# Re-scheduled start-up phase (input transposes, parameter loads, first product) and re-spread depthwise-convolution taps across the attention steps

A Trainium2 kernel in raw Bass, reviewed for correctness before it was run.

## The reference

~~~python
import jax, jax.numpy as jnp
from jax import lax
import numpy as np
D_MODEL = 1024
BATCH = 1
SEQ = 512
DEPTH = 1
N_META = 16
N_HEADS = 16
HEAD_DIM = 64
D_ATTN = N_HEADS * HEAD_DIM
D_CONV = D_MODEL
CONV_WIDTH = 31
D_FF = 4 * D_MODEL
Q_BLOCK = 128
RMS_EPS = 1e-6
LN_EPS = 1e-5
PART_SIZES = [D_ATTN, D_ATTN, D_ATTN, N_HEADS, 2 * D_CONV, D_MODEL, D_MODEL]
PART_OFFSETS = [int(o) for o in np.cumsum([0] + PART_SIZES)]
N_IN = PART_OFFSETS[-1]
kernel_name = "fox_conformer_parallel_gated_hybrid"
def rms_norm(x, g):
    xf = x.astype(jnp.float32)
    y = xf * lax.rsqrt(jnp.mean(xf * xf, axis=-1, keepdims=True) + RMS_EPS)
    return (y * g.astype(jnp.float32)).astype(x.dtype)
def layer_norm(x, g, b):
    xf = x.astype(jnp.float32)
    mu = jnp.mean(xf, axis=-1, keepdims=True)
    xc = xf - mu
    var = jnp.mean(xc * xc, axis=-1, keepdims=True)
    y = xc * lax.rsqrt(var + LN_EPS) * g.astype(jnp.float32) + b.astype(jnp.float32)
    return y.astype(x.dtype)
def forgetting_attention(q, k, v, fg_logit):
    T = q.shape[1]
    scale = HEAD_DIM ** -0.5
    log_f = jax.nn.log_sigmoid(fg_logit.astype(jnp.float32))
    cum = jnp.transpose(jnp.cumsum(log_f, axis=1), (0, 2, 1))
    starts = [0] + list(range(N_META, T, Q_BLOCK))
    ends = starts[1:] + [T]
    outs = []
    for q0, q1 in zip(starts, ends):
        s = jnp.einsum('bqhd,bkhd->bhqk', q[:, q0:q1], k[:, :q1]).astype(jnp.float32) * scale
        s = s + cum[:, :, q0:q1, None] - cum[:, :, None, :q1]
        causal = jnp.arange(q0, q1)[:, None] >= jnp.arange(q1)[None, :]
        s = jnp.where(causal, s, -jnp.inf)
        p = jax.nn.softmax(s, axis=-1).astype(v.dtype)
        outs.append(jnp.einsum('bhqk,bkhd->bqhd', p, v[:, :q1]))
    return jnp.concatenate(outs, axis=1)
def causal_depthwise_conv(u, w, b):
    C = u.shape[-1]
    y = lax.conv_general_dilated(
        u, w[:, None, :].astype(u.dtype), window_strides=(1,),
        padding=((CONV_WIDTH - 1, 0),), dimension_numbers=('NWC', 'WIO', 'NWC'),
        feature_group_count=C)
    return y + b.astype(u.dtype)
def setup_inputs(seed: int = 0) -> dict:
    key = jax.random.key(seed)
    ks = jax.random.split(key, 20)
    nrm = lambda k, shape, fan_in: jax.random.normal(k, shape, jnp.float32) * (fan_in ** -0.5)
    gain = lambda k, shape: 1.0 + 0.02 * jax.random.normal(k, shape, jnp.float32)
    small = lambda k, shape: 0.02 * jax.random.normal(k, shape, jnp.float32)
    return {
        "x": jax.random.normal(ks[0], (BATCH, SEQ, D_MODEL), jnp.float32),
        "meta_tokens": jax.random.normal(ks[1], (N_META, D_MODEL), jnp.float32),
        "norm_mix_gain": gain(ks[2], (DEPTH, D_MODEL)),
        "w_in": nrm(ks[3], (DEPTH, D_MODEL, N_IN), D_MODEL),
        "b_forget": jax.random.uniform(ks[4], (DEPTH, N_HEADS), jnp.float32, 1.0, 6.0),
        "w_attn_out": nrm(ks[5], (DEPTH, D_ATTN, D_MODEL), D_ATTN),
        "b_glu": small(ks[6], (DEPTH, 2 * D_CONV)),
        "conv_dw_w": nrm(ks[7], (DEPTH, CONV_WIDTH, D_CONV), CONV_WIDTH),
        "conv_dw_b": small(ks[8], (DEPTH, D_CONV)),
        "conv_ln_gain": gain(ks[9], (DEPTH, D_CONV)),
        "conv_ln_bias": small(ks[10], (DEPTH, D_CONV)),
        "w_conv_out": nrm(ks[11], (DEPTH, D_CONV, D_MODEL), D_CONV),
        "b_conv_out": small(ks[12], (DEPTH, D_MODEL)),
        "w_out": nrm(ks[13], (DEPTH, D_MODEL, D_MODEL), D_MODEL),
        "norm_mlp_gain": gain(ks[14], (DEPTH, D_MODEL)),
        "w_mlp_up": nrm(ks[15], (DEPTH, D_MODEL, D_FF), D_MODEL),
        "w_mlp_down": nrm(ks[16], (DEPTH, D_FF, D_MODEL), D_FF),
        "final_norm_gain": gain(ks[17], (D_MODEL,)),
    }
def reference(x, meta_tokens, norm_mix_gain, w_in, b_forget, w_attn_out, b_glu,
              conv_dw_w, conv_dw_b, conv_ln_gain, conv_ln_bias, w_conv_out, b_conv_out,
              w_out, norm_mlp_gain, w_mlp_up, w_mlp_down, final_norm_gain):
    B = x.shape[0]
    meta = jnp.broadcast_to(meta_tokens[None].astype(x.dtype), (B, N_META, D_MODEL))
    h_res = jnp.concatenate([meta, x], axis=1)
    T = h_res.shape[1]
    o = PART_OFFSETS
    for l in range(DEPTH):
        hn = rms_norm(h_res, norm_mix_gain[l])
        w_l = w_in[l]
        part = lambda i: hn @ w_l[:, o[i]:o[i + 1]]
        q = part(0).reshape(B, T, N_HEADS, HEAD_DIM)
        k = part(1).reshape(B, T, N_HEADS, HEAD_DIM)
        v = part(2).reshape(B, T, N_HEADS, HEAD_DIM)
        fg = part(3) + b_forget[l]
        glu_in = part(4) + b_glu[l]
        gate_attn = jax.nn.sigmoid(part(5))
        gate_conv = jax.nn.sigmoid(part(6))
        a = forgetting_attention(q, k, v, fg).reshape(B, T, D_ATTN) @ w_attn_out[l]
        u = glu_in[..., :D_CONV] * jax.nn.sigmoid(glu_in[..., D_CONV:])
        c = causal_depthwise_conv(u, conv_dw_w[l], conv_dw_b[l])
        c = jax.nn.silu(layer_norm(c, conv_ln_gain[l], conv_ln_bias[l]))
        c = c @ w_conv_out[l] + b_conv_out[l]
        h_res = h_res + (gate_attn * a + gate_conv * c) @ w_out[l]
        hn = rms_norm(h_res, norm_mlp_gain[l])
        h_res = h_res + jnp.square(jax.nn.relu(hn @ w_mlp_up[l])) @ w_mlp_down[l]
    y = rms_norm(h_res, final_norm_gain)
    return y[:, N_META:]
_drawn_inputs = setup_inputs
def setup_inputs(seed=0):
    import zlib
    import numpy as np
    out = dict(_drawn_inputs(seed))
    spreads = {}
    factors = {'norm_mix_gain': 5.721,
     'b_glu': 7.921,
     'conv_dw_b': 14.712,
     'conv_ln_gain': 27.247,
     'conv_ln_bias': 27.649,
     'b_conv_out': 19.56,
     'norm_mlp_gain': 8.851,
     'final_norm_gain': 8.203}
    for name, (base, spread) in spreads.items():
        noise = np.random.default_rng([zlib.crc32(name.encode()), seed]).standard_normal(out[name].shape)
        drawn = base * np.exp(spread * noise) if base else spread * noise
        out[name] = __import__('jax').numpy.asarray(drawn.astype(out[name].dtype))
    for name, factor in factors.items():
        out[name] = (out[name] * factor).astype(out[name].dtype)
    return out
~~~

## The kernel before

This version passed the check below.

Parts that the change does not touch are left out, as marked.

~~~python
from contextlib import ExitStack
import concourse.bass as bass
from concourse import mybir
F32 = mybir.dt.float32
F32R = mybir.dt.float32r
ALU = mybir.AluOpType
ACT = mybir.ActivationFunctionType
AX_X = mybir.AxisListType.X
P = 128
D = 1024
KT = D // P
NT = 512
META = 16
T = NT + META
H = 16
HD = 64
PAIRS = H // 2
QT = NT // P
TAPS = 31
HALF = T // 2
FF = 4 * D
BLOCKS = FF // D
RMS_EPS = 1e-6
LN_EPS = 1e-5
MASKED = -1.0e30
O_Q, O_K, O_V, O_F = 0, D, 2 * D, 3 * D
O_GLU = O_F + H
O_GA = O_GLU + 2 * D
O_GC = O_GA + D
PAD = TAPS - 1 - META
UW = PAD + T
TAPS_EARLY = 7
TAPS_LATE = TAPS - TAPS_EARLY
RAW = 4
SPLIT = 2
N_F = 0
N_GLU = 1
N_PAIR = N_GLU + 2 * KT
N_GC = N_PAIR + 4 * PAIRS
N_AO = N_GC + KT
N_CO = N_AO + KT
N_WO = N_CO + KT
N_MLP = N_WO + KT
N_ALL = N_MLP + 2 * KT * BLOCKS
R_BGV = TAPS
R_BGS = TAPS + 1
R_CB = TAPS + 2
R_LG = TAPS + 3
R_LB = TAPS + 4
R_CO = TAPS + 5
R_G2 = TAPS + 6
NR = TAPS + 7
def build(nc, x, meta_tokens, norm_mix_gain, w_in, b_forget, w_attn_out, b_glu, conv_dw_w, conv_dw_b,
# ... lines 54 to 56 left out
    with ExitStack() as ctx:
        def sb(name, shape, dt=F32):
            return ctx.enter_context(nc.sbuf_tensor(name, shape, dt))
        def sem(name):
            return ctx.enter_context(nc.semaphore(name))
# ... lines 62 to 94 left out
        with ExitStack() as pairs_only:
            k_a, k_b, q_a, q_b = (pairs_only.enter_context(nc.sbuf_tensor(name, [P, 2, 2, width], F32R))
# ... lines 97 to 100 left out
        decay_dram = nc.dram_tensor("decay_dram", (2, H * T), F32R, kind="Internal").ap()
        pj = ctx.enter_context(nc.psum_tensor("pj", [P, 2, 1024], F32))
        pS = ctx.enter_context(nc.psum_tensor("pS", [P, 1024], F32))
        pTO = ctx.enter_context(nc.psum_tensor("pTO", [P, 1024], F32))
# ... lines 105 to 120 left out
        dec_rows = prob[0:H, :, :].bitcast(F32R)
        def count(k, it=None, per=0):
            return k if it is None else it * per + k
        def wait(eng, signal, k, it=None, per=0):
            if it is None and k <= 0:
                return
            assert k > 0
            eng.wait_ge(signal, count(k, it, per))
        def par(row, m):
            return prm[:, ds(m * NR + row, 1)]
        def feat(buf, m):
            return buf[:, ds(m * NT, NT)]
        def feat_in(buf, m):
            return buf[:, ds(m * T, NT)]
        def conv_gate(m):
            return u[:, ds(m * UW, NT)]
        AT = 512 - HALF
        def prod(c, width=NT):
            return pj[:, c % 2, AT:AT + T] if width == T else pj[:, c % 2, 0:NT]
        def y_psum(t):
            return (pS[:, :], pTO[:, :], pj[:, 0, :], pj[:, 1, :])[t]
        def in_cols(buf, t):
            view = buf[:, :].rearrange("p (m t) -> p m t", t=T)
            return view[:, :, 0:META] if t == QT else view[:, :, META + t * P:META + (t + 1) * P]
        def in_psum(t):
            if t == QT:
                return pS[:, 0:KT * META].rearrange("p (m t) -> p m t", t=META)
            return y_psum(t).rearrange("p (m t) -> p m t", t=P)
        def scores(q):
            nk = META + P * (q + 1)
            at = (0, 512, 0, AT)[q]
            return pS[:, at:at + nk]
        s_raw = [sem(f"s_raw{i}") for i in range(RAW)]
        s_hi = sem("s_hi")
# ... lines 155 to 242 left out
        def _(sp):
            def load(src, c, it=None, per=4):
                if it is not None or c >= RAW:
                    wait(sp, s_hi, c - RAW + 1, it, per)
                    wait(sp, s_lo, c - RAW + 1, it, per)
                sp.dma_start(raw[:, c % RAW, :].rearrange("p (k n) -> p k n", n=P), src).then_inc(s_raw[c % RAW], 16)
            def columns(w, col, rows=None):
                src = w[0][:, ds(col, P)] if rows is None else w[0][rows, ds(col, P)]
                return src.rearrange("(k p) n -> p k n", p=P)
            for t in range(QT):
                sp.dma_start(x_tok[:, t, :], x[0, t * P:(t + 1) * P, :]).then_inc(s_x[t], 16)
            load(columns(w_in, O_F), N_F)
            for c in range(3):
                load(columns(w_in, O_GLU + (1 - c % 2) * D + c // 2 * P), N_GLU + c)
            load(columns(w_in, O_GLU + P), N_GLU + 3)
            with sp.Fori(0, KT // 2 - 1) as it:
                for c in range(4):
                    load(columns(w_in, it * (2 * P) + (O_GLU + (1 - c % 2) * D + (c // 2 + 2) * P)),
# ... lines 261 to 267 left out
            for first, w in ((N_AO, w_attn_out), (N_CO, w_conv_out), (N_WO, w_out)):
                if w is w_out:
                    sp.wait_ge(s_clo, KT)
                    sp.dma_start(x_again, x[0].rearrange("(t p) d -> p t d", p=P)).then_inc(s_again, 16)
                with sp.Fori(0, KT // 4) as it:
                    for j in range(4):
                        load(columns(w, it * (4 * P) + j * P), first + j, it)
            with sp.Fori(0, BLOCKS) as b:
                for j in range(KT):
                    load(columns(w_mlp_up, b * D + j * P), N_MLP + j, b, 2 * KT)
                for j in range(KT):
                    load(columns(w_mlp_down, j * P, ds(b * D, D)), N_MLP + KT + j, b, 2 * KT)
            sp.wait_ge(s_mix, KT)
            sp.dma_start(gain_bc, final_norm_gain.partition_broadcast(P)).then_inc(s_gain, 16)
            for t in range(QT):
                sp.wait_ge(s_y4, t + 1)
                sp.dma_start(out[0, t * P:(t + 1) * P, :], y_tok[:, t, :]).then_inc(s_out, 16)
            sp.wait_ge(s_out, 16 * QT)
        @block.gpsimd
        def _(pool):
            nc.gpsimd.memset(ident[:, :], 0.0).then_inc(s_const, 1)
            nc.gpsimd.memset(mask[:, :], 0.0).then_inc(s_const, 1)
            nc.gpsimd.memset(ones[:, :], 1.0).then_inc(s_const, 1)
            nc.gpsimd.memset(mean_w[:, :], 1.0 / D).then_inc(s_const, 1)
            nc.gpsimd.memset(eps_rms[:, :], RMS_EPS).then_inc(s_const, 1)
            nc.gpsimd.memset(eps_ln[:, :], LN_EPS).then_inc(s_const, 1)
            pool.wait_ge(s_const, 6)
            nc.gpsimd.affine_select(out=ident[:, :], in_=ident[:, :], compare_op=ALU.not_equal, fill=1.0,
                                    base=0, pattern=[[-1, P]], channel_multiplier=1).then_inc(s_const, 1)
            nc.gpsimd.affine_select(out=mask[:, :], in_=mask[:, :], compare_op=ALU.is_ge, fill=MASKED,
                                    base=0, pattern=[[-1, P]], channel_multiplier=1).then_inc(s_const, 1)
            pool.wait_ge(s_f, 9)
            for part in range(2):
                pool.dma_start(decay_dram[part, :].rearrange("(h t) -> h t", t=T),
                               dec_rows[:, part, :]).then_inc(s_decw, 16)
            pool.wait_ge(s_decw, 32)
            def rows(pair, slot):
                pool.dma_start(k_b[HD:HD + 2, slot, :, :].rearrange("p h t -> p (h t)"),
                               decay_dram[:, ds(pair * (2 * T), 2 * T)]).then_inc(s_dec[slot], 16)
            rows(0, 0)
            rows(1, 1)
            with pool.Fori(0, PAIRS // 2 - 1) as it:
                for slot in range(2):
                    pool.wait_ge(s_S, it * 16 + 8 * (slot + 1))
                    rows(it * 2 + (slot + 2), slot)
        @block.scalar
        def _(act):
            A = nc.scalar.activation
            def high(c, it=None, per=4):
                wait(act, s_raw[c % RAW], 16 * (c // RAW + 1), it, 16 * per // RAW)
                wait(act, s_mm, c - SPLIT + 1, it, per)
                A(w_hi[:, c % SPLIT, :], raw[:, c % RAW, :], ACT.Copy).then_inc(s_hi, 1)
            act.dma_start(x_meta, meta_tokens[:, :]).then_inc(s_x[QT], 16)
            act.dma_start(gain_in, norm_mix_gain[0].partition_broadcast(P)).then_inc(s_g1, 16)
            for r0, rows, src in ((0, TAPS, conv_dw_w[0]), (R_BGV, 2, b_glu[0].rearrange("(a d) -> a d", d=D)),
                                  (R_CB, 1, conv_dw_b), (R_LG, 1, conv_ln_gain), (R_LB, 1, conv_ln_bias),
                                  (R_CO, 1, b_conv_out), (R_G2, 1, norm_mlp_gain)):
                act.dma_start(prow[r0:r0 + rows, :], src).then_inc(s_par, 16)
            act.dma_start(bf[:, :], b_forget.rearrange("a h -> h a")).then_inc(s_bf, 16)
            act.wait_ge(s_const, 6)
            def token_root(i, t):
                n = P if t < QT else META
                src = x_tok[:, t, :] if t < QT else x_meta
                act.wait_ge(s_x[t], 16)
                wait(act, s_ss, i)
                A(junk[0:n, 0:D], src, ACT.Square, accum_out=ss[0:n, t:t + 1]).then_inc(s_ss, 1)
                act.wait_ge(s_ss, i + 1)
                A(sd[0:n, t:t + 1], ss[0:n, t:t + 1], ACT.Sqrt, bias=eps_rms[0:n, :], scale=1.0 / D).then_inc(s_sd, 1)
            def in_high(i, t):
                act.wait_ge(s_xT, i + 1)
                A(in_cols(in_hi, t), in_psum(t), ACT.Copy).then_inc(s_inhi, 1)
            token_root(0, QT)
            for i in range(QT):
                token_root(i + 1, i)
                if i >= 2:
                    in_high(i - 2, i - 2)
            high(0)
            in_high(2, 2)
            in_high(3, QT)
            in_high(4, 3)
            high(1)
            act.wait_ge(s_const, 8)
            A(ident_r[:, :], ident[:, :], ACT.Copy).then_inc(s_constr, 1)
            A(mask_r[:, :], mask[:, :], ACT.Copy).then_inc(s_constr, 1)
            act.wait_ge(s_pT, 1)
            A(prm[:, :], pS[:, 512:512 + KT * NR], ACT.Copy).then_inc(s_sig, 1)
            act.wait_ge(s_sig, 1)
            act.wait_ge(s_f, 2)
            A(f_e, f_e, ACT.Abs).then_inc(s_f, 1)
            act.wait_ge(s_f, 3)
            A(f_e, f_e, ACT.Exp, scale=-1.0).then_inc(s_f, 1)
            act.wait_ge(s_f, 4)
            A(f_e, f_e, ACT.Ln, bias=ones[0:H, 0:1]).then_inc(s_f, 1)
            with act.Fori(0, KT // 2) as it:
                for j in range(2):
                    m = it * 2 + j
                    high(N_GLU + 2 * j + 1, it)
                    act.wait_ge(s_mm, it * 4 + (N_GLU + 2 * j + 1))
                    act.wait_ge(s_u, it * 2 + (j + 1))
                    A(vT[:, :], prod(N_GLU + 2 * j, T), ACT.Sigmoid, bias=par(R_BGS, m)).then_inc(s_sig, 1)
                    high(N_GLU + 2 * j + 2, it)
            act.wait_ge(s_f, 7)
            A(dec_rows[:, 0, :], f_m, ACT.Copy).then_inc(s_f, 1)
            def softmax(s, k, it=None):
                U = 8 * k + s
                wait(act, s_max, U + 1, it, 16)
                wait(act, s_T, U - 1, it, 16)
                nk = META + P * (s % QT + 1)
                A(prob[:, s % 2, 0:nk], scores(s % QT), ACT.Exp, bias=nmax[:, s:s + 1],
                  accum_out=rsum[:, s:s + 1]).then_inc(s_exp, 1)
            def probs_real(s, k, it=None):
                U = 8 * k + s
                wait(act, s_T, U + 1, it, 16)
                wait(act, s_pv, U - 1, it, 16)
                nr = P * (s % QT + 1)
                A(pT_meta[:, s % 2, :], pO7[0:META, 0:P], ACT.Copy).then_inc(s_pm, 1)
                A(pT[:, s % 2, 0:nr], pT6[:, 0:nr], ACT.Copy).then_inc(s_pr, 1)
            def out_high(k, it=None):
                wait(act, s_oT, k + 1, it, 2)
                A(feat(mid_hi, count(k, it, 2)), pT6, ACT.Copy).then_inc(s_ohi, 1)
            def pair_step(s, k, it=None):
                c = N_PAIR + 4 * k + s // 2
                if s % 2 == 0 and c > N_PAIR:
                    wait(act, s_mm, c, it, 8)
                if s == 0 and k > 0:
                    A(feat(ga, count(k - 1, it, 2)), prod(c - 1), ACT.Copy).then_inc(s_gev, 1)
                if s == 2:
                    wait(act, s_vT, 2 * k, it, 4)
                    A(vT[:, :], prod(c - 1, T), ACT.Copy).then_inc(s_vev, 1)
                if s in (4, 6):
                    dst, width, scale, done = (q_a, NT, HD ** -0.5, s_qh) if s == 4 else (k_a, T, 1.0, s_kh)
# ... lines 399 to 402 left out
                if s == 4:
                    wait(act, s_qh, 2 * k + 2, it, 4)
                    A(q_b[0:HD, k % 2, :, :], q_a[0:HD, k % 2, :, :].bitcast(F32), ACT.Copy).then_inc(s_dup, 1)
                if s == 6:
                    wait(act, s_kh, 2 * k + 2, it, 4)
                    A(k_a[HD:P, k % 2, :, :], k_a[0:HD, k % 2, :, :].bitcast(F32), ACT.Copy).then_inc(s_dup, 1)
                if s % 2 == 0:
                    high(c + 1, it, 8)
                if s == 4:
                    wait(act, s_vT, 2 * k + 1, it, 4)
                    A(v_real[:, k % 2, :], pT6, ACT.Copy).then_inc(s_v, 1)
                if s == 5:
                    wait(act, s_vT, 2 * k + 2, it, 4)
                    A(v_meta[:, k % 2, :], pT6[0:META, 0:P], ACT.Copy).then_inc(s_v, 1)
            def attention_step(s, k, it=None):
                if s == 0 and k >= 2:
# ... lines 419 to 432 left out
            for k in (PAIRS, PAIRS + 1):
                for s in range(8):
                    c = N_PAIR + 4 * k + s // 2
                    if s % 2 == 0:
                        act.wait_ge(s_mm, c)
                        if c == N_GC:
                            A(feat(ga, KT - 1), prod(c - 1), ACT.Copy).then_inc(s_gev, 1)
                        else:
                            act.wait_ge(s_conv, KT * TAPS)
                            A(conv_gate(c - 1 - N_GC), prod(c - 1), ACT.Copy).then_inc(
                                s_gev if c < N_AO - 1 else s_ev, 1)
                    attention_step(s, k)
                    if s % 2 == 0:
                        high(c + 1)
                    if k > PAIRS and s == 2:
                        act.wait_ge(s_mu, 1)
                        A(bc[:, 0, :], pS[:, 0:NT], ACT.Copy).then_inc(s_mus, 1)
                    if k > PAIRS and 3 <= s <= 6:
                        for m in (2 * s - 6, 2 * s - 5):
# ... lines 452 to 454 left out
            act.wait_ge(s_var, KT)
            A(bc[:, 1, :], pS[:, NT:2 * NT], ACT.Sqrt, bias=eps_ln[:, :]).then_inc(s_lsd, 1)
            act.wait_ge(s_mm, N_AO)
            A(conv_gate(KT - 1), prod(N_AO - 1), ACT.Copy).then_inc(s_ev, 1)
            act.wait_ge(s_ev, 2)
            def conv_high(m):
                act.wait_ge(s_s, m + 1)
                A(feat_in(in_hi, m), feat(cv, m), ACT.Copy).then_inc(s_chi, 1)
            for m in range(KT):
                high(N_AO + m + 1)
                A(feat(ga, m), feat(ga, m), ACT.Sigmoid).then_inc(s_gas, 1)
                act.wait_ge(s_t, m + 1)
                A(pT[:, m % 2, :], feat(cv, m), ACT.Identity, bias=par(R_LB, m), scale=par(R_LG, m)).then_inc(s_y, 1)
                A(prob[:, m % 2, 0:NT], feat(cv, m), ACT.Sigmoid, bias=par(R_LB, m), scale=par(R_LG, m)).then_inc(s_y, 1)
                A(conv_gate(m), conv_gate(m), ACT.Sigmoid).then_inc(s_gcs, 1)
                if m:
                    conv_high(m - 1)
            conv_high(KT - 1)
            with act.Fori(0, KT // 4) as it:
                for j in range(4):
                    m = it * 4 + j
                    high(N_CO + j + 1, it)
                    act.wait_ge(s_mix, m + 1)
                    A(feat(mid_hi, m), feat(ga, m), ACT.Copy).then_inc(s_mhi, 1)
            for m in range(KT):
                high(N_WO + m + 1)
                act.wait_ge(s_rT, m + 1)
                A(feat(res, m), pT6 if m % 2 == 0 else pO7, ACT.Copy).then_inc(s_res, 1)
                act.wait_ge(s_ev, N_WO + m - N_AO + 3)
                A(feat_in(in_hi, m), feat(res, m), ACT.Copy, scale=par(R_G2, m)).then_inc(s_ghi, 1)
                wait(act, s_hacc, m)
                A(prob[:, m % 2, 0:NT], feat(res, m), ACT.Square).then_inc(s_hsq, 1)
            def mlp(k, it=None):
                for j in range(KT):
                    c = N_MLP + 2 * KT * k + j
                    high(c + 1, it, 2 * KT)
                    if k == 0 and j == 0:
                        act.wait_ge(s_hsum, 1)
                        A(bc[:, 0, :], pS[:, 0:NT], ACT.Sqrt, bias=eps_rms[:, :]).then_inc(s_hsd, 1)
                    wait(act, s_relu, KT * k + j + 1, it, KT)
                    A(prob[:, j % 2, 0:NT], pT[:, j % 2, :], ACT.Square).then_inc(s_hf, 1)
                    wait(act, s_hf, KT * k + j + 1, it, KT)
                    A(feat(mid_hi, j), prob[:, j % 2, 0:NT], ACT.Copy).then_inc(s_fhi, 1)
                for j in range(KT):
                    c = N_MLP + 2 * KT * k + KT + j
# ... lines 500 to 505 left out
            for t in range(QT):
                act.wait_ge(s_yT, t + 1)
                wait(act, s_yss, t)
                A(junk[:, 0:D], y_psum(t), ACT.Square, accum_out=ss[:, t:t + 1]).then_inc(s_yss, 1)
                act.wait_ge(s_yss, t + 1)
                A(sd[:, t:t + 1], ss[:, t:t + 1], ACT.Sqrt, bias=eps_rms[:, :], scale=1.0 / D).then_inc(s_ysd, 1)
        @block.vector
        def _(dve):
            V = nc.vector
# ... lines 515 to 517 left out
                                ALU.subtract).then_inc(s_lo, 1)
            V.memset(f_one, 1.0).then_inc(s_one, 1)
            V.memset(q_b[HD:HD + 2, :, :, :].bitcast(F32), 1.0).then_inc(s_one2, 1)
            dve.wait_ge(s_g1, 16)
            def scale_tokens(i, t):
                n = P if t < QT else META
                dve.wait_ge(s_sd, i + 1)
                V.reciprocal(rstd[0:n, t:t + 1], sd[0:n, t:t + 1]).then_inc(s_rstd, 1)
                dve.wait_ge(s_rstd, i + 1)
                V.scalar_tensor_tensor(out=xs_tok[:, t, :] if t < QT else xs_meta,
                                       in0=x_tok[:, t, :] if t < QT else x_meta, scalar=rstd[0:n, t:t + 1],
                                       in1=gain_in[0:n, :], op0=ALU.mult, op1=ALU.mult).then_inc(s_xs, 1)
            def in_low(i, t):
                dve.wait_ge(s_inhi, i + 1)
                V.tensor_tensor(in_cols(in_lo, t), in_psum(t), in_cols(in_hi, t).bitcast(F32),
                                ALU.subtract).then_inc(s_inlo, 1)
            scale_tokens(0, QT)
            for i in range(QT):
                scale_tokens(i + 1, i)
                if i >= 2:
                    in_low(i - 2, i - 2)
            low(0)
            in_low(2, 2)
            in_low(3, QT)
            in_low(4, 3)
            low(1)
            dve.wait_ge(s_sig, 1)
            dve.wait_ge(s_xs, QT + 1)
            V.memset(u[:, :].rearrange("p (m t) -> p m t", t=UW)[:, :, 0:PAD], 0.0).then_inc(s_u, 1)
            dve.wait_ge(s_mm, N_F + 1)
            dve.wait_ge(s_bf, 16)
            V.tensor_scalar(f_e, prod(N_F, T)[0:H, :], bf[:, :], None, ALU.add).then_inc(s_f, 1)
            V.tensor_scalar(f_m, prod(N_F, T)[0:H, :], bf[:, :], 0.0, ALU.add, ALU.min).then_inc(s_f, 1)
            low(2)
            dve.wait_ge(s_f, 5)
# ... lines 553 to 555 left out
            V.tensor_tensor_scan(f_m, f_one, f_l, 0.0, ALU.mult, ALU.add).then_inc(s_f, 1)
            def tap(j, m, done):
                dst = feat(cv, m)
                src = u[:, ds(m * UW + j, NT)]
                if j == 0:
                    V.tensor_scalar(dst, src, par(0, m), par(R_CB, m), ALU.mult, ALU.add).then_inc(s_conv, 1)
                else:
                    dve.wait_ge(s_conv, done)
                    V.scalar_tensor_tensor(out=dst, in0=src, scalar=par(j, m), in1=dst, op0=ALU.mult,
                                           op1=ALU.add).then_inc(s_conv, 1)
            with dve.Fori(0, KT // 2) as it:
                for jj in range(2):
                    m = it * 2 + jj
                    g = N_GLU + 2 * jj
                    low(g + 2, it)
                    dve.wait_ge(s_mm, it * 4 + (g + 2))
                    dve.wait_ge(s_sig, it * 2 + (jj + 2))
                    V.scalar_tensor_tensor(out=u[:, ds(m * UW + PAD, T)], in0=prod(g + 1, T), scalar=par(R_BGV, m),
                                           in1=vT[:, :], op0=ALU.add, op1=ALU.mult).then_inc(s_u, 1)
# ... lines 575 to 581 left out
            def row_max(s, k, it=None):
                U = 8 * k + s
                wait(dve, s_S, U + 1, it, 16)
                V.tensor_reduce(nmax[:, s:s + 1], scores(s % QT), AX_X, ALU.max, negate=True).then_inc(s_max, 1)
            def sum_reciprocal(s, k, it=None):
                U = 8 * k + s
                wait(dve, s_exp, U + 1, it, 16)
                V.reciprocal(rinv[:, s:s + 1], rsum[:, s:s + 1]).then_inc(s_rinv, 1)
            def head_out(s, k, it=None):
                U = 8 * k + s
                wait(dve, s_pv, U + 1, it, 16)
                wait(dve, s_rinv, U + 1, it, 16)
                at = (s % QT) * P + (s // QT) * HD
                V.tensor_scalar(o_sb[:, k % 2, at:at + HD], pO7[:, P:P + HD], rinv[:, s:s + 1], None,
                                ALU.mult).then_inc(s_o, 1)
            def late(k):
                return [0, 0] + [TAPS_LATE // 6] * 6 if k == 0 else [TAPS_LATE // 8] * 8
            def taps(s, k, it, first, last):
                for i in range(first, last):
                    j = TAPS_EARLY + i
                    m = count(k, it, 2)
                    tap(j, m, count(KT * TAPS_EARLY + TAPS_LATE * k + i, it, 2 * TAPS_LATE))
            def attention_step(s, k, it=None):
                if 1 <= k <= PAIRS:
                    row_max(s, k - 1, it)
                if s in (4, 6) and k < PAIRS:
                    c = N_PAIR + 4 * k + s // 2 - 1
                    hi, dst, rows, width, scale, ready, done = (
                        (q_a, q_a, slice(HD, P), NT, HD ** -0.5, s_qh, s_ql) if s == 4 else
                        (k_a, k_b, slice(0, HD), T, 1.0, s_kh, s_kl))
                    for h in range(2):
                        wait(dve, ready, 2 * k + 2, it, 4)
                        V.scalar_tensor_tensor(out=dst[rows, k % 2, h, :], in0=prod(c, width)[h * HD:(h + 1) * HD, :],
                                               scalar=scale, in1=hi[0:HD, k % 2, h, :].bitcast(F32), op0=ALU.mult,
                                               op1=ALU.subtract).then_inc(done, 1)
                t0, n = sum(late(k)[:s]), late(k)[s]
                if s % 2 == 0 and k == 0 and s > 0:
                    low(N_PAIR + s // 2 + 1)
                if k < PAIRS:
                    taps(s, k, it, t0, t0 + min(n, 1))
                before = (7, k - 2) if s == 0 else (s - 1, k - 1)
                has = k >= 2 if s == 0 else 1 <= k <= PAIRS
                if has:
                    sum_reciprocal(*before, it)
                if k < PAIRS:
                    taps(s, k, it, t0 + min(n, 1), t0 + n)
                if has:
                    head_out(*before, it)
                if s == 2 and k >= 2:
                    wait(dve, s_ohi, k - 1, it, 2)
                    V.tensor_tensor(feat(mid_lo, count(k - 2, it, 2)), pT6,
                                    feat(mid_hi, count(k - 2, it, 2)).bitcast(F32), ALU.subtract).then_inc(s_olo, 1)
            def pair_step(s, k, it=None):
                c = N_PAIR + 4 * k + s // 2
# ... lines 636 to 661 left out
            for m in range(KT):
# ... lines 663 to 665 left out
                if m:
                    silu(m - 1)
                dve.wait_ge(s_mm, c + 1)
                dve.wait_ge(s_gas, m + 1)
                V.tensor_tensor(feat(ga, m), prod(c), feat(ga, m), ALU.mult).then_inc(s_ev, 1)
            silu(KT - 1)
            with dve.Fori(0, KT // 4) as it:
                for j in range(4):
                    m = it * 4 + j
                    c = N_CO + j
                    low(c + 1, it)
                    dve.wait_ge(s_mm, it * 4 + (c + 1))
                    dve.wait_ge(s_gcs, m + 1)
                    V.scalar_tensor_tensor(out=pT[:, j % 2, :], in0=prod(c), scalar=par(R_CO, m), in1=conv_gate(m),
# ... lines 680 to 686 left out
            for m in range(KT):
                c = N_WO + m
                low(c + 1)
                dve.wait_ge(s_mm, c + 1)
                dve.wait_ge(s_res, m + 1)
                V.tensor_tensor(feat(res, m), prod(c), feat(res, m), ALU.add).then_inc(s_ev, 1)
                dve.wait_ge(s_ghi, m + 1)
                V.scalar_tensor_tensor(out=feat_in(in_lo, m), in0=feat(res, m), scalar=par(R_G2, m),
# ... lines 695 to 699 left out
            def mlp(k, it=None):
                for j in range(KT):
                    c = N_MLP + 2 * KT * k + j
                    low(c + 1, it, 2 * KT)
                    if k == 0 and j == 0:
                        dve.wait_ge(s_hsd, 1)
                        V.reciprocal(bc[:, 0, :], bc[:, 0, :]).then_inc(s_hr, 1)
                        dve.wait_ge(s_hr, 1)
                    wait(dve, s_mm, c + 1, it, 2 * KT)
                    V.scalar_tensor_tensor(out=pT[:, j % 2, :], in0=prod(c), scalar=0.0, in1=bc[:, 0, :],
                                           op0=ALU.max, op1=ALU.mult).then_inc(s_relu, 1)
# ... lines 711 to 713 left out
                for j in range(KT):
                    c = N_MLP + 2 * KT * k + KT + j
                    if c + 1 < N_ALL:
                        low(c + 1, it, 2 * KT)
                    wait(dve, s_mm, c + 1, it, 2 * KT)
                    V.tensor_tensor(feat(res, j), prod(c), feat(res, j), ALU.add).then_inc(s_acc, 1)
            mlp(0)
            with dve.Fori(0, BLOCKS - 2) as it:
# ... lines 722 to 724 left out
            for t in range(QT):
                dve.wait_ge(s_ysd, t + 1)
                V.reciprocal(rstd[:, t:t + 1], sd[:, t:t + 1]).then_inc(s_yr, 1)
                dve.wait_ge(s_yr, t + 1)
                V.scalar_tensor_tensor(out=y_tok[:, t, :], in0=y_psum(t), scalar=rstd[:, t:t + 1], in1=gain_bc,
                                       op0=ALU.mult, op1=ALU.mult).then_inc(s_y4, 1)
        @block.tensor
        def _(pe):
            mm = nc.tensor.matmul
            def chunk(c, part, parts, rhs_hi, rhs_lo, width=NT, first=None):
                stride = T if rhs_hi is in_hi else NT
                full = width == T
# ... lines 737 to 752 left out
                if part == parts - 1:
                    last.then_inc(s_mm, 1)
            def begin(c, it=None, per=4):
                wait(pe, s_lo, c + 1, it, per)
                wait(pe, s_ev, c - N_AO + 1, it, per)
            pe.wait_ge(s_const, 8)
            for i, t in enumerate((0, 1, 2, QT, 3)):
                pe.wait_ge(s_xs, t + 2 if t < QT else 1)
                if t == QT:
                    pe.wait_ge(s_inlo, 1)
                for m in range(KT):
                    src = xs_tok[:, t, m * P:(m + 1) * P] if t < QT else xs_meta[:, m * P:(m + 1) * P]
                    n = P if t < QT else META
                    last = nc.tensor.transpose(in_psum(t)[:, m, :], src, ident[0:n, 0:n])
                last.then_inc(s_xT, 1)
            pe.wait_ge(s_par, 16 * 7)
            for m in range(KT):
                last = nc.tensor.transpose(pS[:, 512 + m * NR:512 + (m + 1) * NR], prow[:, m * P:(m + 1) * P],
                                           ident[0:NR, 0:NR])
            last.then_inc(s_pT, 1)
            pe.wait_ge(s_lo, 1)
            pe.wait_ge(s_inlo, QT + 1)
            chunk(0, 0, 1, in_hi, in_lo, T)
            with pe.Fori(0, KT // 2) as it:
                for j in range(2):
                    g = N_GLU + 2 * j
                    pe.wait_ge(s_lo, it * 4 + (g + 1))
                    pe.wait_ge(s_sig, it * 2 + (j + 1))
                    chunk(g, 0, 1, in_hi, in_lo, T)
                    pe.wait_ge(s_lo, it * 4 + (g + 2))
# ... lines 783 to 785 left out
            def unit_scores(s, k, it=None):
                U = 8 * k + s
# ... lines 788 to 797 left out
                for a, b in (((0, nk),) if q < 3 else ((0, HALF), (HALF, nk))):
# ... lines 799 to 802 left out
                    if diagonal:
                        last = mm(dst[:, nk - P:nk], ident_r[:, :], mask_r[:, :], start=False, stop=True)
                last.then_inc(s_S, 1)
            def unit_transpose(s, k, it=None):
                U = 8 * k + s
# ... lines 808 to 811 left out
                for t in range(s % QT + 1):
                    last = nc.tensor.transpose(pT6[:, t * P:(t + 1) * P],
                                               prob[:, s % 2, META + t * P:META + (t + 1) * P], ident[:, :])
                last.then_inc(s_T, 1)
            def unit_out(s, k, it=None):
                U = 8 * k + s
# ... lines 818 to 824 left out
                for t in range(q + 1):
                    last = mm(dst, pT[:, s % 2, t * P:(t + 1) * P],
                              v_real[:, k % 2, t * P + h * HD:t * P + (h + 1) * HD], start=False, stop=t == q)
                last.then_inc(s_pv, 1)
            def pair_step(s, k, it=None):
                c = N_PAIR + 4 * k + s // 2
# ... lines 831 to 858 left out
                if k < PAIRS and s == 4:
                    wait(pe, s_vev, k + 1, it, 2)
                    for t in range(QT):
                        last = nc.tensor.transpose(pT6[:, t * P:(t + 1) * P], vT[:, META + t * P:META + (t + 1) * P],
                                                   ident[:, :])
                    last.then_inc(s_vT, 1)
                if k < PAIRS and s == 5:
                    wait(pe, s_v, 2 * k + 1, it, 4)
                    nc.tensor.transpose(pT6[:, 0:P], vT[:, 0:P], ident[:, :]).then_inc(s_vT, 1)
            def pair_out(k, it=None):
                wait(pe, s_o, 8 * k + 8, it, 16)
                for q in range(QT):
                    last = nc.tensor.transpose(pT6[:, q * P:(q + 1) * P], o_sb[:, k % 2, q * P:(q + 1) * P], ident[:, :])
                last.then_inc(s_oT, 1)
            pe.wait_ge(s_sig, KT + 1)
            pe.wait_ge(s_u, KT + 1)
            pe.wait_ge(s_constr, 2)
# ... lines 876 to 885 left out
            for s in range(8):
                pair_step(s, PAIRS + 1)
                if s == 1:
                    pe.wait_ge(s_conv, KT * TAPS)
                    pe.wait_ge(s_exp, 8 * PAIRS)
                    for m in range(KT):
                        last = mm(pS[:, 0:NT], mean_w[:, :], cv[:, m * NT:(m + 1) * NT], start=m == 0, stop=m == KT - 1)
                    last.then_inc(s_mu, 1)
                if 3 <= s <= 6:
                    for m in (2 * s - 6, 2 * s - 5):
# ... lines 896 to 898 left out
            for n0, hi, lo, ready in ((N_AO, mid_hi, mid_lo, s_olo), (N_CO, in_hi, in_lo, s_clo)):
                with pe.Fori(0, KT // 4) as it:
                    for j in range(4):
                        begin(n0 + j, it)
                        chunk(n0 + j, 0, 1, hi, lo,
                              first=(lambda kt: pe.wait_ge(ready, kt + 1)) if j == 0 else None)
            for m in range(KT):
                c = N_WO + m
                begin(c)
                wait(pe, s_again, 16 if m == 0 else 0)
                for t in range(QT):
                    last = nc.tensor.transpose((pT6 if m % 2 == 0 else pO7)[:, t * P:(t + 1) * P],
                                               x_again[:, t, m * P:(m + 1) * P], ident[:, :])
                last.then_inc(s_rT, 1)
                chunk(c, 0, 1, mid_hi, mid_lo, first=(lambda kt: pe.wait_ge(s_mlo, kt + 1)) if m == 0 else None)
            def mlp_begin(c, k, j, it, up):
                wait(pe, s_lo, c + 1, it, 2 * KT)
# ... lines 916 to 925 left out
            def mlp(k, it=None):
                for j in range(KT):
                    c = N_MLP + 2 * KT * k + j
                    mlp_begin(c, k, j, it, True)
                    first = (lambda kt: pe.wait_ge(s_glo, kt + 1)) if k == 0 and j == 0 else None
                    chunk(c, 0, 2, in_hi, in_lo, first=first)
                    if k == 0 and j == 0:
                        pe.wait_ge(s_hacc, KT + 1)
                        mm(pS[:, 0:NT], mean_w[:, :], bc[:, 1, :], start=True, stop=True).then_inc(s_hsum, 1)
                    chunk(c, 1, 2, in_hi, in_lo, first=first)
                for j in range(KT):
                    c = N_MLP + 2 * KT * k + KT + j
                    mlp_begin(c, k, j, it, False)
                    chunk(c, 0, 1, mid_hi, mid_lo,
                          first=(lambda kt: wait(pe, s_flo, KT * k + kt + 1, it, KT)) if j == 0 else None)
            mlp(0)
            with pe.Fori(0, BLOCKS - 2) as it:
# ... lines 943 to 950 left out
_INS = ["x", "meta_tokens", "norm_mix_gain", "w_in", "b_forget", "w_attn_out", "b_glu", "conv_dw_w", "conv_dw_b",
        "conv_ln_gain", "conv_ln_bias", "w_conv_out", "b_conv_out", "w_out", "norm_mlp_gain", "w_mlp_up",
        "w_mlp_down", "final_norm_gain"]
_OUTS = [((1, NT, D), "float32")]
def kernel(**inputs):
# ... lines 956 to 961 left out
    for name in _INS:
        a = _np.ascontiguousarray(inputs[name])
        arrays[f"in_{name}_dram"] = a
        args.append(nc.dram_tensor(f"in_{name}_dram", a.shape, _mybir.dt.from_np(a.dtype), kind="ExternalInput").ap())
    for i, (shape, dtype) in enumerate(_OUTS):
        dt = _mybir.dt.from_np(_np.dtype(dtype))
        args.append(nc.dram_tensor(f"out_{i}_dram", shape, dt, kind="ExternalOutput").ap())
# ... lines 969 to 973 left out
~~~

## The change

The change shortens the start of the kernel and evens out VectorE work during attention. Meta tokens become the first input tile, input transposes rotate through `pj[:, 1]`, `pS` and `pTO`, and parameter loads move to the gpsimd queue. The square-root table is warmed early, and the forget-gate product starts on its first half of columns before the last tiles arrive. Two middle taps per channel block run during pair step 0, and the remaining 22 follow one pair later in a 3/3/3/3/2/3/2/3 pattern, with per-block waits before the convolution gate reuses `u`.

~~~diff
--- before.py
+++ after.py
@@ -29,9 +29,12 @@
 O_GC = O_GA + D
 PAD = TAPS - 1 - META
 UW = PAD + T
 TAPS_EARLY = 7
-TAPS_LATE = TAPS - TAPS_EARLY
+TAPS_MID = 2
+TAPS_LATE = TAPS - TAPS_EARLY - TAPS_MID
+TAPS_STEP = (3, 3, 3, 3, 2, 3, 2, 3)
+assert sum(TAPS_STEP) == TAPS_LATE
 RAW = 4
 SPLIT = 2
 N_F = 0
 N_GLU = 1
@@ -141,12 +144,13 @@
             return (pS[:, :], pTO[:, :], pj[:, 0, :], pj[:, 1, :])[t]
         def in_cols(buf, t):
             view = buf[:, :].rearrange("p (m t) -> p m t", t=T)
             return view[:, :, 0:META] if t == QT else view[:, :, META + t * P:META + (t + 1) * P]
+        ORDER = (QT,) + tuple(range(QT))
         def in_psum(t):
             if t == QT:
-                return pS[:, 0:KT * META].rearrange("p (m t) -> p m t", t=META)
-            return y_psum(t).rearrange("p (m t) -> p m t", t=P)
+                return pj[:, 1, 0:KT * META].rearrange("p (m t) -> p m t", t=META)
+            return (pS[:, :], pTO[:, :], pj[:, 1, :], pS[:, :])[t].rearrange("p (m t) -> p m t", t=P)
         def scores(q):
             nk = META + P * (q + 1)
             at = (0, 512, 0, AT)[q]
             return pS[:, at:at + nk]
@@ -250,9 +254,12 @@
                 src = w[0][:, ds(col, P)] if rows is None else w[0][rows, ds(col, P)]
                 return src.rearrange("(k p) n -> p k n", p=P)
             for t in range(QT):
                 sp.dma_start(x_tok[:, t, :], x[0, t * P:(t + 1) * P, :]).then_inc(s_x[t], 16)
-            load(columns(w_in, O_F), N_F)
+                if t == 0:
+                    sp.dma_start(gain_in, norm_mix_gain[0].partition_broadcast(P)).then_inc(s_g1, 16)
+                if t == 2:
+                    load(columns(w_in, O_F), N_F)
             for c in range(3):
                 load(columns(w_in, O_GLU + (1 - c % 2) * D + c // 2 * P), N_GLU + c)
             load(columns(w_in, O_GLU + P), N_GLU + 3)
             with sp.Fori(0, KT // 2 - 1) as it:
@@ -284,48 +291,49 @@
                 sp.dma_start(out[0, t * P:(t + 1) * P, :], y_tok[:, t, :]).then_inc(s_out, 16)
             sp.wait_ge(s_out, 16 * QT)
         @block.gpsimd
         def _(pool):
+            nc.gpsimd.memset(eps_rms[:, :], RMS_EPS).then_inc(s_const, 1)
             nc.gpsimd.memset(ident[:, :], 0.0).then_inc(s_const, 1)
             nc.gpsimd.memset(mask[:, :], 0.0).then_inc(s_const, 1)
             nc.gpsimd.memset(ones[:, :], 1.0).then_inc(s_const, 1)
             nc.gpsimd.memset(mean_w[:, :], 1.0 / D).then_inc(s_const, 1)
-            nc.gpsimd.memset(eps_rms[:, :], RMS_EPS).then_inc(s_const, 1)
             nc.gpsimd.memset(eps_ln[:, :], LN_EPS).then_inc(s_const, 1)
             pool.wait_ge(s_const, 6)
             nc.gpsimd.affine_select(out=ident[:, :], in_=ident[:, :], compare_op=ALU.not_equal, fill=1.0,
                                     base=0, pattern=[[-1, P]], channel_multiplier=1).then_inc(s_const, 1)
             nc.gpsimd.affine_select(out=mask[:, :], in_=mask[:, :], compare_op=ALU.is_ge, fill=MASKED,
                                     base=0, pattern=[[-1, P]], channel_multiplier=1).then_inc(s_const, 1)
+            for r0, rows, src in ((0, TAPS, conv_dw_w[0]), (R_BGV, 2, b_glu[0].rearrange("(a d) -> a d", d=D)),
+                                  (R_CB, 1, conv_dw_b), (R_LG, 1, conv_ln_gain), (R_LB, 1, conv_ln_bias),
+                                  (R_CO, 1, b_conv_out), (R_G2, 1, norm_mlp_gain)):
+                pool.dma_start(prow[r0:r0 + rows, :], src).then_inc(s_par, 16)
+            pool.dma_start(bf[:, :], b_forget.rearrange("a h -> h a")).then_inc(s_bf, 16)
             pool.wait_ge(s_f, 9)
             for part in range(2):
                 pool.dma_start(decay_dram[part, :].rearrange("(h t) -> h t", t=T),
                                dec_rows[:, part, :]).then_inc(s_decw, 16)
             pool.wait_ge(s_decw, 32)
-            def rows(pair, slot):
+            def rows_back(pair, slot):
                 pool.dma_start(k_b[HD:HD + 2, slot, :, :].rearrange("p h t -> p (h t)"),
                                decay_dram[:, ds(pair * (2 * T), 2 * T)]).then_inc(s_dec[slot], 16)
-            rows(0, 0)
-            rows(1, 1)
+            rows_back(0, 0)
+            rows_back(1, 1)
             with pool.Fori(0, PAIRS // 2 - 1) as it:
                 for slot in range(2):
                     pool.wait_ge(s_S, it * 16 + 8 * (slot + 1))
-                    rows(it * 2 + (slot + 2), slot)
+                    rows_back(it * 2 + (slot + 2), slot)
         @block.scalar
         def _(act):
             A = nc.scalar.activation
             def high(c, it=None, per=4):
                 wait(act, s_raw[c % RAW], 16 * (c // RAW + 1), it, 16 * per // RAW)
                 wait(act, s_mm, c - SPLIT + 1, it, per)
                 A(w_hi[:, c % SPLIT, :], raw[:, c % RAW, :], ACT.Copy).then_inc(s_hi, 1)
             act.dma_start(x_meta, meta_tokens[:, :]).then_inc(s_x[QT], 16)
-            act.dma_start(gain_in, norm_mix_gain[0].partition_broadcast(P)).then_inc(s_g1, 16)
-            for r0, rows, src in ((0, TAPS, conv_dw_w[0]), (R_BGV, 2, b_glu[0].rearrange("(a d) -> a d", d=D)),
-                                  (R_CB, 1, conv_dw_b), (R_LG, 1, conv_ln_gain), (R_LB, 1, conv_ln_bias),
-                                  (R_CO, 1, b_conv_out), (R_G2, 1, norm_mlp_gain)):
-                act.dma_start(prow[r0:r0 + rows, :], src).then_inc(s_par, 16)
-            act.dma_start(bf[:, :], b_forget.rearrange("a h -> h a")).then_inc(s_bf, 16)
-            act.wait_ge(s_const, 6)
+            act.wait_ge(s_const, 1)
+            A(sd[:, 0:1], eps_rms[:, :], ACT.Sqrt).then_inc(s_sd, 1)
+            act.wait_ge(s_sd, 1)
             def token_root(i, t):
                 n = P if t < QT else META
                 src = x_tok[:, t, :] if t < QT else x_meta
                 act.wait_ge(s_x[t], 16)
@@ -335,24 +343,24 @@
                 A(sd[0:n, t:t + 1], ss[0:n, t:t + 1], ACT.Sqrt, bias=eps_rms[0:n, :], scale=1.0 / D).then_inc(s_sd, 1)
             def in_high(i, t):
                 act.wait_ge(s_xT, i + 1)
                 A(in_cols(in_hi, t), in_psum(t), ACT.Copy).then_inc(s_inhi, 1)
-            token_root(0, QT)
-            for i in range(QT):
-                token_root(i + 1, i)
+            for i, t in enumerate(ORDER):
+                token_root(i, t)
                 if i >= 2:
-                    in_high(i - 2, i - 2)
-            high(0)
-            in_high(2, 2)
-            in_high(3, QT)
-            in_high(4, 3)
+                    in_high(i - 2, ORDER[i - 2])
+                if i == 3:
+                    high(0)
+            for i in (3, 4):
+                in_high(i, ORDER[i])
             high(1)
             act.wait_ge(s_const, 8)
             A(ident_r[:, :], ident[:, :], ACT.Copy).then_inc(s_constr, 1)
             A(mask_r[:, :], mask[:, :], ACT.Copy).then_inc(s_constr, 1)
             act.wait_ge(s_pT, 1)
-            A(prm[:, :], pS[:, 512:512 + KT * NR], ACT.Copy).then_inc(s_sig, 1)
+            A(prm[:, :], pTO[:, 512:512 + KT * NR], ACT.Copy).then_inc(s_sig, 1)
             act.wait_ge(s_sig, 1)
+            high(2)
             act.wait_ge(s_f, 2)
             A(f_e, f_e, ACT.Abs).then_inc(s_f, 1)
             act.wait_ge(s_f, 3)
             A(f_e, f_e, ACT.Exp, scale=-1.0).then_inc(s_f, 1)
@@ -360,13 +368,13 @@
             A(f_e, f_e, ACT.Ln, bias=ones[0:H, 0:1]).then_inc(s_f, 1)
             with act.Fori(0, KT // 2) as it:
                 for j in range(2):
                     m = it * 2 + j
-                    high(N_GLU + 2 * j + 1, it)
                     act.wait_ge(s_mm, it * 4 + (N_GLU + 2 * j + 1))
                     act.wait_ge(s_u, it * 2 + (j + 1))
                     A(vT[:, :], prod(N_GLU + 2 * j, T), ACT.Sigmoid, bias=par(R_BGS, m)).then_inc(s_sig, 1)
                     high(N_GLU + 2 * j + 2, it)
+                    high(N_GLU + 2 * j + 3, it)
             act.wait_ge(s_f, 7)
             A(dec_rows[:, 0, :], f_m, ACT.Copy).then_inc(s_f, 1)
             def softmax(s, k, it=None):
                 U = 8 * k + s
@@ -405,9 +413,9 @@
                     A(q_b[0:HD, k % 2, :, :], q_a[0:HD, k % 2, :, :].bitcast(F32), ACT.Copy).then_inc(s_dup, 1)
                 if s == 6:
                     wait(act, s_kh, 2 * k + 2, it, 4)
                     A(k_a[HD:P, k % 2, :, :], k_a[0:HD, k % 2, :, :].bitcast(F32), ACT.Copy).then_inc(s_dup, 1)
-                if s % 2 == 0:
+                if s % 2 == 0 and c > N_PAIR:
                     high(c + 1, it, 8)
                 if s == 4:
                     wait(act, s_vT, 2 * k + 1, it, 4)
                     A(v_real[:, k % 2, :], pT6, ACT.Copy).then_inc(s_v, 1)
@@ -437,10 +445,11 @@
                         act.wait_ge(s_mm, c)
                         if c == N_GC:
                             A(feat(ga, KT - 1), prod(c - 1), ACT.Copy).then_inc(s_gev, 1)
                         else:
-                            act.wait_ge(s_conv, KT * TAPS)
-                            A(conv_gate(c - 1 - N_GC), prod(c - 1), ACT.Copy).then_inc(
+                            m = c - 1 - N_GC
+                            act.wait_ge(s_conv, KT * (TAPS_EARLY + TAPS_MID) + TAPS_LATE * (m + 1))
+                            A(conv_gate(m), prod(c - 1), ACT.Copy).then_inc(
                                 s_gev if c < N_AO - 1 else s_ev, 1)
                     attention_step(s, k)
                     if s % 2 == 0:
                         high(c + 1)
@@ -520,9 +529,9 @@
             V.memset(q_b[HD:HD + 2, :, :, :].bitcast(F32), 1.0).then_inc(s_one2, 1)
             dve.wait_ge(s_g1, 16)
             def scale_tokens(i, t):
                 n = P if t < QT else META
-                dve.wait_ge(s_sd, i + 1)
+                dve.wait_ge(s_sd, i + 2)
                 V.reciprocal(rstd[0:n, t:t + 1], sd[0:n, t:t + 1]).then_inc(s_rstd, 1)
                 dve.wait_ge(s_rstd, i + 1)
                 V.scalar_tensor_tensor(out=xs_tok[:, t, :] if t < QT else xs_meta,
                                        in0=x_tok[:, t, :] if t < QT else x_meta, scalar=rstd[0:n, t:t + 1],
@@ -530,17 +539,15 @@
             def in_low(i, t):
                 dve.wait_ge(s_inhi, i + 1)
                 V.tensor_tensor(in_cols(in_lo, t), in_psum(t), in_cols(in_hi, t).bitcast(F32),
                                 ALU.subtract).then_inc(s_inlo, 1)
-            scale_tokens(0, QT)
-            for i in range(QT):
-                scale_tokens(i + 1, i)
+            for i, t in enumerate(ORDER):
+                scale_tokens(i, t)
                 if i >= 2:
-                    in_low(i - 2, i - 2)
+                    in_low(i - 2, ORDER[i - 2])
             low(0)
-            in_low(2, 2)
-            in_low(3, QT)
-            in_low(4, 3)
+            for i in (3, 4):
+                in_low(i, ORDER[i])
             low(1)
             dve.wait_ge(s_sig, 1)
             dve.wait_ge(s_xs, QT + 1)
             V.memset(u[:, :].rearrange("p (m t) -> p m t", t=UW)[:, :, 0:PAD], 0.0).then_inc(s_u, 1)
@@ -593,15 +600,12 @@
                 wait(dve, s_rinv, U + 1, it, 16)
                 at = (s % QT) * P + (s // QT) * HD
                 V.tensor_scalar(o_sb[:, k % 2, at:at + HD], pO7[:, P:P + HD], rinv[:, s:s + 1], None,
                                 ALU.mult).then_inc(s_o, 1)
-            def late(k):
-                return [0, 0] + [TAPS_LATE // 6] * 6 if k == 0 else [TAPS_LATE // 8] * 8
             def taps(s, k, it, first, last):
-                for i in range(first, last):
-                    j = TAPS_EARLY + i
-                    m = count(k, it, 2)
-                    tap(j, m, count(KT * TAPS_EARLY + TAPS_LATE * k + i, it, 2 * TAPS_LATE))
+                for i in range(sum(TAPS_STEP[:s]) + first, sum(TAPS_STEP[:s]) + last):
+                    tap(TAPS_EARLY + TAPS_MID + i, count(k - 1, it, 2),
+                        count(KT * (TAPS_EARLY + TAPS_MID) + TAPS_LATE * (k - 1) + i, it, 2 * TAPS_LATE))
             def attention_step(s, k, it=None):
                 if 1 <= k <= PAIRS:
                     row_max(s, k - 1, it)
                 if s in (4, 6) and k < PAIRS:
@@ -613,19 +617,22 @@
                         wait(dve, ready, 2 * k + 2, it, 4)
                         V.scalar_tensor_tensor(out=dst[rows, k % 2, h, :], in0=prod(c, width)[h * HD:(h + 1) * HD, :],
                                                scalar=scale, in1=hi[0:HD, k % 2, h, :].bitcast(F32), op0=ALU.mult,
                                                op1=ALU.subtract).then_inc(done, 1)
-                t0, n = sum(late(k)[:s]), late(k)[s]
                 if s % 2 == 0 and k == 0 and s > 0:
                     low(N_PAIR + s // 2 + 1)
-                if k < PAIRS:
-                    taps(s, k, it, t0, t0 + min(n, 1))
+                if k == 0:
+                    for i in range(KT * TAPS_MID * s // 8, KT * TAPS_MID * (s + 1) // 8):
+                        j, m = divmod(i, KT)
+                        tap(TAPS_EARLY + j, m, KT * (TAPS_EARLY + j) if j == 0 else KT * TAPS_EARLY + i - KT + 1)
+                elif k <= PAIRS:
+                    taps(s, k, it, 0, 1)
                 before = (7, k - 2) if s == 0 else (s - 1, k - 1)
                 has = k >= 2 if s == 0 else 1 <= k <= PAIRS
                 if has:
                     sum_reciprocal(*before, it)
-                if k < PAIRS:
-                    taps(s, k, it, t0 + min(n, 1), t0 + n)
+                if 1 <= k <= PAIRS:
+                    taps(s, k, it, 1, TAPS_STEP[s])
                 if has:
                     head_out(*before, it)
                 if s == 2 and k >= 2:
                     wait(dve, s_ohi, k - 1, it, 2)
@@ -755,25 +762,34 @@
             def begin(c, it=None, per=4):
                 wait(pe, s_lo, c + 1, it, per)
                 wait(pe, s_ev, c - N_AO + 1, it, per)
             pe.wait_ge(s_const, 8)
-            for i, t in enumerate((0, 1, 2, QT, 3)):
-                pe.wait_ge(s_xs, t + 2 if t < QT else 1)
-                if t == QT:
-                    pe.wait_ge(s_inlo, 1)
+            for i, t in enumerate(ORDER):
+                pe.wait_ge(s_xs, i + 1)
+                if i >= 3:
+                    pe.wait_ge(s_inlo, i - 2)
                 for m in range(KT):
                     src = xs_tok[:, t, m * P:(m + 1) * P] if t < QT else xs_meta[:, m * P:(m + 1) * P]
                     n = P if t < QT else META
                     last = nc.tensor.transpose(in_psum(t)[:, m, :], src, ident[0:n, 0:n])
                 last.then_inc(s_xT, 1)
             pe.wait_ge(s_par, 16 * 7)
+            pe.wait_ge(s_inlo, 3)
             for m in range(KT):
-                last = nc.tensor.transpose(pS[:, 512 + m * NR:512 + (m + 1) * NR], prow[:, m * P:(m + 1) * P],
+                last = nc.tensor.transpose(pTO[:, 512 + m * NR:512 + (m + 1) * NR], prow[:, m * P:(m + 1) * P],
                                            ident[0:NR, 0:NR])
             last.then_inc(s_pT, 1)
             pe.wait_ge(s_lo, 1)
-            pe.wait_ge(s_inlo, QT + 1)
-            chunk(0, 0, 1, in_hi, in_lo, T)
+            for h in range(2):
+                if h == 1:
+                    pe.wait_ge(s_inlo, QT + 1)
+                for i in range(3 * KT):
+                    kt, what = divmod(i, 3)
+                    last = mm(prod(N_F, T)[:, h * HALF:(h + 1) * HALF],
+                              (w_hi, w_hi, w_lo)[what][:, N_F % SPLIT, kt * P:(kt + 1) * P],
+                              (in_hi, in_lo, in_hi)[what][:, kt * T + h * HALF:kt * T + (h + 1) * HALF],
+                              start=i == 0, stop=i == 3 * KT - 1)
+            last.then_inc(s_mm, 1)
             with pe.Fori(0, KT // 2) as it:
                 for j in range(2):
                     g = N_GLU + 2 * j
                     pe.wait_ge(s_lo, it * 4 + (g + 1))
~~~

## The check

The check is the build for the chip, then a run in the instruction-level simulator with its race detector on. The run must end, and the outputs must be finite and agree with the reference within bounds. The ways it can end:

A. it passes
B. a data race: two accesses to the same memory (SBUF, PSUM or DRAM) that nothing orders, a PSUM bank conflict among them
C. a semaphore race: a wait that different increments can meet, or an increment or clear that is not ordered with a wait and can change what the wait sees
D. deadlock or hang: instructions wait on each other for ever, whether the build finds the cycle, the simulator stops, or the run times out
E. NaN or inf turns up in an output or on the way
F. wrong values: finite, but they differ from the reference by more than the check allows
G. a read of memory that was never written or still holds another tile's data, or an access out of bounds
H. the build refuses the kernel: no space, an operand or instruction that the hardware rules do not allow, or a check of the builder such as low-precision accumulation
I. the chip stops the program with an error

## The review, before the run

**Input PSUM rotation.** The sequence is meta in `pj[:,1,0:128]`, t0 in `pS`, t1 in `pTO`, t2 in `pj[:,1]`, t3 in `pS`.
- `if i >= 3: pe.wait_ge(s_inlo, i - 2)` gives 1 before t2 and 2 before t3. Those are exactly the `in_low` calls that drain meta and t0.
- Each `in_low` waits for its `in_high`, so both readers are finished.
- The parameter transposes move to `pTO[:, 512:816]`, inside one bank, behind `pe.wait_ge(s_inlo, 3)`, which means t1 is drained.
- While `in_high(i)` reads one region, `in_low(i-1)` reads another, so no bank is shared.

**Split first product.** `prod(N_F, T)` is `pj[:,0,248:776]`.
- The halves are 248–511 and 512–775, one bank each, and each has its own `start`. Nothing earlier uses `pj[:,0]`.
- Half 0 reads input columns 0–263: meta 0–15, t0 16–143, t1 144–271. `s_inlo >= 3` covers these.
- Half 1 waits for `QT + 1`.
- ScalarE and VectorE may still be writing t2/t3 columns (272 up), which are disjoint. Strided disjoint accesses of this kind already ran unordered in the earlier version.
- `s_mm` still rises once.

**Warm-up and `s_sd`.** One extra increment is matched by `dve.wait_ge(s_sd, i + 2)`. ScalarE waits for it before column 0 of `sd` is rewritten. `eps_rms` is now the first memset, so `wait_ge(s_const, 1)` names it, provided GpSimd increments complete in order. Each core works through the instructions in order, so they should. `ones` is used only after `s_const >= 8`.

**Weight split order.** ScalarE now issues 0, 1, 2, then 3–6 per trip, ending at 18. Pair step 0 skips `high(18)`, and step 2 continues with 19, so there is no gap and no duplicate.
- `high(4)` waits `s_mm >= 3`, that is, chunk 2. Chunk 2 needs `low(2)`, and `high(2)` has already been issued.
- `high(6)` waits for 5, that is, chunk 4. Chunk 4 needs `low(4)`, which needs `high(4)`, also issued earlier.
- On the last trip, `high(18)` waits `s_mm >= 17` and the fifth load of slot 2 (16·5 = 80). No cycle appears.

**Taps.** Early 56 + mid 16 + late 8·22 = 248 = `KT * TAPS`, which is what TensorE still waits for.
- Mid tap i runs at step i//2. For j=1 it waits 56 + i − 7, exactly when tap i − 8 on the same block is counted.
- Late tap i of block k−1 waits 72 + 22(k−1) + i.
- In the loop, k=2,3 with stride 2 cover blocks 1–6. Static k=1 and k=8 cover 0 and 7. The multiplier 44 matches two blocks.
- The order of accumulation per block is unchanged, so numerics are too.

**`u` reused as gate.** Taps of block 7 now run during k=8, when ScalarE writes `conv_gate(0..2)`. The wait 72 + 22(m+1) covers all taps of block m. Block m reads `u` only up to m·542 + 541, so writes and reads stay inside their own blocks. `conv_gate(7)` follows `s_mu` and `s_var`, hence `s_conv >= 248`. The mean matmul at k=9 cannot block taps of k=8.

**Loads.** `gain_in` on sync, and `prow` and `bf` on gpsimd, keep their semaphores and full-count waits. The padding memset of `u` still follows `s_sig` and `s_xs`.

**Least trusted place.** `high(0)` now precedes the last `token_root`. If the view `junk` overlaid `w_hi`, slot 0 would be overwritten. Its allocation is not shown; the slice `0:D` fits a view wider than 1024, such as the 2·528 columns of `prob`. Next is the partial wait on `s_const`.

Chances: A 86%, B 4%, C 3%, D 3%, E 0.5%, F 2%, G 0.5%, H 0.8%, I 0.2%.

Forecast: A

## The result

The version passed the check.

## Why

The run shows only that the whole version passes. No run with a single wait removed is shown, so every slip below is not run.

**Input tiles in PSUM.** `ORDER` is meta, 0, 1, 2, 3. These go to `pj[:, 1, 0:128]`, `pS`, `pTO`, `pj[:, 1, :]` and `pS`.
- TensorE's `if i >= 3: pe.wait_ge(s_inlo, i - 2)` gives 1 before token tile 2 and 2 before token tile 3. Those counts mean meta and token tile 0 have been drained.
- Each `in_low` waits on `s_inhi`, so ScalarE's read of the tile is also over.
- With a wait one lower at i = 4, the order between token tile 0's last read and the write of `pS` would rest on VectorE's program order: TensorE also waits for `s_xs` at 5, and VectorE issues that scaling after `in_low(1)`.

**Parameter transposes.** They now go to `pTO[:, 512:816]`, which held part of token tile 1. The new `pe.wait_ge(s_inlo, 3)` covers it, since token tile 1 is position 2 in `ORDER`.

**Split first product.** Half 0 reads columns 0 to 263, and token tile 1 fills 144 to 271, so three drained tiles suffice.
- Columns from 272 up may still be written, and they are disjoint from those read.
- Half 1 waits for `QT + 1`, which also means `pj[:, 1]` is drained before the first GLU chunk uses it.
- The halves occupy `pj[:, 0, 248:512]` and `[512:776]`, one bank each. Each has its own `start=i == 0`, and because the banks differ neither clears the other's written-bits.
- Only the last matmul raises `s_mm`.

**The extra `s_sd` increment.** The warm-up Sqrt adds one, and the VectorE wait became `dve.wait_ge(s_sd, i + 2)`. With the old `i + 1`, the first reciprocal could run on the warm-up's increment, before the meta column of `sd` was written.

**`eps_rms`.** Its memset is now first in GpSimd's stream, so the first `s_const` increment is its own. Left in fifth place, it could have been read unwritten after `act.wait_ge(s_const, 1)`.

**Weight splits.** ScalarE issues 2, then 3 to 6 in the first trip and 15 to 18 in the fourth. `c > N_PAIR` drops `high(18)` at k = 0, s = 0, since `c` is 17 there. Without that condition, 18 would be issued twice and `s_hi` would run one ahead.

**Taps.** 56 early, 16 middle and 8 · 22 late make 248, the `KT * TAPS` that TensorE still awaits.
- For middle tap i with j = 1 the wait is 56 + i − 7, the count after the previous tap on that block.
- Late taps wait on 72 + 22(k − 1) + i, the full count before them.
- Each block's taps still run in index order.

**`u` reused for the gate.** Late taps now extend into k = 8, where ScalarE begins writing `conv_gate`.
- The wait `KT * (TAPS_EARLY + TAPS_MID) + TAPS_LATE * (m + 1)` is 94 for block 0, its last tap.
- Block m's taps read up to m·542 + 541, so later blocks are untouched.
- Had the wait stayed `KT * TAPS`, ScalarE would stop at k = 8, s = 2. VectorE spreads the last block's taps over all eight steps and waits on `s_exp` between them, so a deadlock is likely. The exact step depends on ScalarE's attention lines, which are left out.

**Not settled.** The definition of `junk` is left out, and `high(0)` now precedes the last `token_root`. The pass makes a harmful overlap with `w_hi` unlikely but does not show where `junk` lies. The heads of the VectorE pair loops are also left out, so coverage of blocks 1 to 6 is inferred from the counts.

## On a chip

A simulator pass says nothing of speed, so whether the earlier Sqrt, the new load queues and the respread taps save time on a chip is not run. The parameter loads now go through GpSimd, and the Trainium skill's page "SBUF — State Buffer" says descriptor generation there is held up while VectorE runs in a two-port mode, which would delay them without changing values.

## The review in hindsight

The forecast was right, and counting decided it. The sharpest step was reading the new gate wait against the moved taps: "The wait 72 + 22(m+1) covers all taps of block m", together with the bound of m·542 + 541 on reads. That closes a place where a buffer starts to be overwritten before all of its readers finish. Matching the warm-up's increment to `i + 2` closed another quiet hazard.

Two steps were thinner than they sounded. "While `in_high(i)` reads one region, `in_low(i-1)` reads another" treats ScalarE as only one tile ahead of VectorE. The full case rests on TensorE's `s_inlo` waits, which the review did quote just before. "k=2,3 with stride 2 cover blocks 1–6" was stated as fact though those loop heads are left out; it agrees with the multiplier and the totals.

Naming `junk` as the least trusted place was fair, since the printed lines cannot settle it.

## What to carry to other kernels

When an increment is added to a shared semaphore, go through every wait on it and recount it: a wait for an increment that comes after the new one must rise, as VectorE's wait on `s_sd` did here, and a wait for an earlier one must not. Check too that the new increment is ordered with the others. When work moves to a later step, recompute every wait that used the old total, and check whether a wait for the whole total would now block an engine that the remaining work depends on. When a consumer starts on part of a buffer, compare every range it reads with the ranges the counted producers have written, since producers need not finish in index order.
